# A change to a kernel

A Trainium2 kernel in raw Bass. Each change is traced through the code before it is run; then its result is given, and at the end why.

## The inputs

From the reference program:

~~~python
D_MODEL = 1024
BATCH = 1
SEQ = 512
DEPTH = 2
DEC_BATCH = 8
DEC_SEQ = 1
PAST_LEN = 2048
PAGE_SIZE = 128
N_A_LAYERS = DEPTH // 2
N_B_LAYERS = DEPTH - N_A_LAYERS
SSM_GROUP = 16
SSM_GROUPS = D_MODEL // SSM_GROUP
SSM_STATE = 64
DT_MIN = 0.001
DT_MAX = 0.1
N_HEADS = 16
QK_NOPE = 64
QK_ROPE = 32
V_HEAD = 64
Q_LORA = 512
KV_LORA = 256
ROPE_THETA = 10000.0
Q_BLOCK = 128
SM_SCALE = 1.0 / math.sqrt(QK_NOPE + QK_ROPE)
NEG_INF = -1e30
PEER_HEADS = 8
N_KEYS = 128
N_EXPERTS = N_KEYS * N_KEYS
PEER_D_KEY = 256
PEER_TOPK = 16
PEER_TOKEN_BLOCK = 128
EPS = 1e-6
kernel_name = "yoco_s5_mla_peer_adaln_step"
~~~

The reference program's inputs, by name, type and shape:

~~~text
x_prompt: float32 [1, 512, 1024]
x_sample: float32 [8, 1, 1024]
state_ssm_re: float32 [1, 8, 64, 64]
state_ssm_im: float32 [1, 8, 64, 64]
cache_kv_latent: float32 [160, 128, 256]
cache_k_rope: float32 [160, 128, 32]
page_table: int32 [8, 16]
c_prompt: float32 [1, 1024]
c_sample: float32 [8, 1024]
w_mod: float32 [2, 1024, 6144]
b_mod: float32 [2, 6144]
g_norm: float32 [2, 2, 1024]
ssm_a_re: float32 [1, 64, 64]
ssm_a_im: float32 [1, 64, 64]
ssm_log_dt: float32 [1, 64]
ssm_b_re: float32 [1, 64, 64, 16]
ssm_b_im: float32 [1, 64, 64, 16]
ssm_c_re: float32 [1, 64, 16, 64]
ssm_c_im: float32 [1, 64, 16, 64]
ssm_d: float32 [1, 1024]
ssm_w_glu: float32 [1, 1024, 2048]
w_mod_kv: float32 [1024, 2048]
b_mod_kv: float32 [2048]
g_kv_norm: float32 [1024]
w_dkv: float32 [1024, 256]
g_ckv: float32 [256]
w_kr: float32 [1024, 32]
w_ukv: float32 [256, 16, 128]
w_dq: float32 [1, 1024, 512]
g_cq: float32 [1, 512]
w_uq: float32 [1, 512, 1536]
w_o: float32 [1, 1024, 1024]
peer_w_q: float32 [2, 1024, 2048]
peer_keys: float32 [2, 8, 2, 128, 128]
peer_u: float32 [2, 16384, 1024]
peer_v: float32 [2, 16384, 1024]
w_mod_final: float32 [1024, 2048]
b_mod_final: float32 [2048]
g_final: float32 [1024]
~~~

## The kernel

This version passes the check below. Parts that the changes do not touch are left out, as marked.

~~~python
from contextlib import ExitStack
import numpy as np
import concourse.bass as bass
from concourse import mybir
F32 = mybir.dt.float32
I32 = mybir.dt.int32
U32 = mybir.dt.uint32
ALU = mybir.AluOpType
ACT = mybir.ActivationFunctionType
AX = mybir.AxisListType
P = 128
D = 1024
KD = D // P
SEQ = 512
NTILE = SEQ // P
NB = 8
NC9 = 1 + NB
EPS = 1e-6
G = 64
GP = 16
N = 64
TC = 8
CH = SEQ // TC
UC = CH + 2 * NB
RG = 16
PH = 8
# ... lines 27 to 30 left out
RING = 6
SGRP = 8
NH = 16
NOPE = 64
ROPE = 32
QKD = NOPE + ROPE
VH = 64
QL = 512
KVL = 256
PAST = 2048
SM_SCALE = QKD ** -0.5
# ... lines 42 to 47 left out
def program(nc, a):
    with ExitStack() as ctx:
        sem_names = {}
        def sem(name):
            sem_names[name] = ctx.enter_context(nc.semaphore(name))
            return sem_names[name]
        ARENA = 53200
        arena = ctx.enter_context(nc.sbuf_tensor("arena", [P, ARENA], F32))
        psum = ctx.enter_context(nc.psum_tensor("psum", [P, 8, 512], F32))
        def at(off, n, p0=0, p1=P):
            assert off + n <= ARENA, (off, n)
            return arena[p0:p1, off:off + n]
# ... lines 60 to 70 left out
        IDENT = o; o += P
        IOTA = o; o += TOPK
        SEL = o; o += NB
        EYE = o; o += 32
        SILU = o; o += KD * NC9
        ONES = o; o += 16
        STAT = o; o += 64
        MODB = o; o += 2 * MB
        LAMT = o; o += 8 * (G // 2)
# ... lines 80 to 83 left out
        R32_END = o
# ... lines 85 to 105 left out
        ident = at(IDENT, P)
# ... lines 107 to 144 left out
        stat = at(STAT, 64)
# ... lines 146 to 243 left out
        PMOD = o; o += 6 * D
# ... lines 245 to 256 left out
        DOTS = LAMT
# ... lines 258 to 387 left out
        KVC = KVL + ROPE
        o = FIXED_END
        WDKV = o; o += KD * KVC
# ... lines 391 to 395 left out
        SMASK = o; o += NB * NB
        SUB = o; o += 1 + NB
        GCKV = o; o += KVL
        GCQ = o; o += QL
        assert o <= KEYS + 2 * PH * P
        KT = WDKV
        WO = KT + NH * SEQ
        assert WO + KD * D <= o
        QTM = o; o += NH * SEQ
        VV = o; o += NTILE * NH * VH
        WKT = VV
        WK = o; o += 2 * NH * NOPE
        WV = o; o += 2 * NH * VH
        CKVT = o; o += 2 * (SEQ + NB)
        KRT = o; o += SEQ + NB
        KVR = o; o += 2 * KVC
# ... lines 412 to 443 stand in the diff
        kt_ = at(KT, NH * SEQ).rearrange("p (h t) -> p h t", h=NH)
# ... lines 445 to 460 stand in the diff
        s_mm1 = sem("attention_mods_loaded")
        s_mmr = sem("attention_mods_ready")
        s_hin = sem("attention_inputs_ready")
# ... lines 464 to 467 left out
        s_tlc = sem("latent_transposes_copied")
# ... lines 469 to 483 left out
        s_ktr = sem("rotary_keys_spread")
# ... lines 485 to 491 left out
        s_pv = sem("head_outputs")
        s_on = sem("head_outputs_scaled")
        s_ot = sem("outputs_transposed")
        s_otc = sem("output_transposes_copied")
# ... lines 496 to 515 stand in the diff
        FMODS = PMOD
        FOUT = HTR
        def out_no(t):
# ... lines 519 to 521 left out
        def _(sp):
# ... lines 523 to 525 left out
            def mod_loads(first, last, places):
# ... lines 527 to 617 left out
            def peer_tiles(layer, x_in, xs_in, x_out, xs_out, meanwhile=None):
# ... lines 619 to 625 left out
                def store(t):
                    b = t % 5
                    sp.wait_ge(s_xn, out_no(t) + layer)
                    dst = x_out[P * b:P * (b + 1)] if b < 4 else xs_out
# ... lines 630 to 679 left out
            def mod_rows(rows, done):
                r = slice(0, 1) if rows == P else slice(1, NC9)
                for m, c0 in ((0, 12 * D), (2, 6 * D)):
                    src = mod_dram[r, c0:c0 + 2 * D]
                    sp.dma_start(at(MMOD + m * D, 2 * D, 0, rows), src.partition_broadcast(P) if rows == P
                                 else src).then_inc(done, 16)
            def attention_weights():
                sp.wait_ge(s_pq, 20)
                sp.wait_ge(s_ps, 20)
                for dst, src in ((WDKV, "w_dkv"), (WDQ, "w_dq"), (WUQ, "w_uq"), (CSN, "rope_mask")):
                    n_ = a[src].shape[1]
                    sp.dma_start(at(dst, n_), a[src]).then_inc(s_mw, 16)
                sp.dma_start(at(SUB + 1, NB).bitcast(I32), a["pages"]).then_inc(s_mw, 16)
                sp.dma_start(at(GCKV, KVL), a["g_ckv"].partition_broadcast(P)).then_inc(s_mw, 16)
                sp.dma_start(at(GCQ, QL), a["g_cq"].partition_broadcast(P)).then_inc(s_mw, 16)
                mod_rows(P, s_mw)
            def attention_sync():
                def gains(rows):
                    sp.dma_start(at(MHT, D, 0, rows), a["g_kv_norm"].partition_broadcast(rows)).then_inc(s_mm1, 16)
# ... lines 699 to 708 left out
                for dst, src, rows in ((WK, "w_k", P), (WV, "w_v", P), (WKT, "w_kt", NOPE)):
                    n_ = a[src].shape[1]
                    sp.dma_start(at(dst, n_, 0, rows), a[src]).then_inc(s_lw, 16)
                for j in range(5):
# ... lines 713 to 721 left out
                    sp.dma_start(kd, kvr[:, 0:KVL]).then_inc(s_kvs[j % 2], 16)
                    sp.dma_start(rd, kvr[:, KVL:KVC]).then_inc(s_kvs[j % 2], 16)
# ... lines 724 to 728 left out
                sp.dma_start(at(WO, KD * D), a["w_o"]).then_inc(s_mw, 16)
                sp.dma_start(at(MH, D), mod_dram[0:1, 8 * D:9 * D].partition_broadcast(P)).then_inc(s_mw, 16)
                sp.dma_start(at(MH + D, D, 0, NB), mod_dram[1:NC9, 8 * D:9 * D]).then_inc(s_mw, 16)
                for j in range(5):
                    if j == 2 or j == 3 or j == 4:
                        sp.wait_ge(s_rst[j % 2], row_no(STORES, "residual", j - 2))
                    else:
                        sp.wait_ge(s_hin, 10)
                    src = x2_dram[P * j:P * (j + 1)] if j < 4 else x2s_dram
# ... lines 738 to 744 stand in the diff
                peer_keys(1)
                sp.wait_ge(s_yy, 5)
                attention_store(4)
# ... lines 748 to 750 left out
            def attention_store(j):
                sp.wait_ge(s_x3, j + 1)
                dst = x3_dram[P * j:P * (j + 1)] if j < 4 else x3s_dram
                sp.dma_start(dst, at(MX + (j % 2) * D, D, 0, rows5(j))).then_inc(s_rst[j % 2], 16)
# ... lines 755 to 760 left out
        def _(pool):
            n = [0]
            def link(ins):
                n[0] += 1
                ins.then_inc(pool_step, 1)
                pool.wait_ge(pool_step, n[0])
            pool.memset(ones, 1.0).then_inc(s_const, 1)
            pool.wait_ge(s_tabs, 1)
            shape = [P, G, GP]
# ... lines 770 to 786 left out
            def gather(t, m, ix):
# ... lines 788 to 791 left out
                pool.indirect_dma_start(ring[r], None, a[f"peer_uv{t // 5}"],
                                        bass.IndirectOffsetOnAxis(ap=ix, axis=0)).then_inc(landed[r], 16)
            def peer_gathers(layer):
                for t in range(5 * layer, 5 * layer + 4):
                    idx = at(IDXP + (t % 2) * P, P).bitcast(I32)
# ... lines 797 to 800 left out
                ixs = at(IXS, SGRP).bitcast(I32)
# ... lines 802 to 804 left out
            def attention_pool():
                pool.wait_ge(s_tqh, 5)
                pool.wait_ge(s_tlc, 10)
                pool.tensor_copy(kt_[NOPE:QKD], at(KRT, SEQ, NOPE, QKD).unsqueeze(1).to_broadcast([ROPE, NH, SEQ])
# ... lines 809 to 826 stand in the diff
        @block.scalar
        def _(act):
            n = [0]
            def link(ins):
                n[0] += 1
                ins.then_inc(act_step, 1)
                act.wait_ge(act_step, n[0])
            act.wait_ge(s_in, 32)
            act.activation(at(U2 + NPAR, KD * NC9), at(SILU, KD * NC9), ACT.Exp, scale=-1.0).then_inc(s_silu, 1)
            act.wait_ge(s_par, 16)
            act.activation(small[0], log_dt, ACT.Exp).then_inc(s_dt, 1)
# ... lines 838 to 840 left out
            act.activation(small[7], small[6], ACT.Sin, scale=-1.0, bias=stat[:, 60:61]).then_inc(s_sin, 1)
            def mod_evac(first, last):
# ... lines 843 to 860 left out
            act.activation(at(MINB, D, 0, NB), at(TMP + D, D, 0, NB), ACT.Square,
                           accum_out=stat[0:NB, 4:5]).then_inc(s_sq, 1)
            act.wait_ge(s_ms, 1)
            act.activation(stat[:, 8:13], stat[:, 8:13], ACT.Sqrt).then_inc(s_rt, 1)
            for key in [k for k in ROUNDS if WHO[k[0]] == "A"]:
# ... lines 866 to 868 left out
                ps = half(no)
# ... lines 870 to 889 left out
            for gp in range(2):
                act.activation(hxv[0:64, gp], hpv[64 * gp:64 * gp + 64, 0], ACT.Copy).then_inc(s_hx, 1)
# ... lines 892 to 896 left out
            for j in range(5):
                rows = P if j < 4 else NB
# ... lines 899 to 901 left out
                act.activation(zt[j % 2][:, :, 0:rows],
                               psum[:, 2 * (j % 2):2 * (j % 2) + 2, :].rearrange(
                                   "p b (k t) -> p (b k) t", k=4)[:, :, 0:rows], ACT.Copy).then_inc(s_zc, 1)
# ... lines 905 to 911 left out
            def peer_squares(t):
                R = rows_of(t)
                act.wait_ge(s_rld[t % 2], row_no(LOADS, f"peer{t // 5}", t % 5))
                act.activation(psum[0:R, 4:6, :].rearrange("p b n -> p (b n)"), at(XT + (t % 2) * D, D, 0, R), ACT.Square,
                               accum_out=stat[0:R, t % 2:t % 2 + 1]).then_inc(s_sq, 1)
# ... lines 917 to 983 left out
            def final_squares(t):
                j, R = t - 5, rows_of(t)
                act.wait_ge(s_xn, out_no(t))
                act.activation(psum[0:R, 4:6, :].rearrange("p b n -> p (b n)"), at(HT + (t % 2) * D, D, 0, R), ACT.Square,
                               accum_out=stat[0:R, 40 + j:41 + j]).then_inc(s_sq, 1)
            def final_roots(t):
                j, R = t - 5, rows_of(t)
                act.wait_ge(s_ms, norm_no("final", j))
                act.activation(stat[0:R, 45 + j:46 + j], stat[0:R, 45 + j:46 + j], ACT.Sqrt).then_inc(s_rt, 1)
# ... lines 993 to 1018 left out
            def input_squares(j):
# ... lines 1020 to 1023 left out
                act.activation(at(OTT, D, 0, R), x, ACT.Square, accum_out=stat[0:R, 16:17]).then_inc(s_sq, 1)
                act.wait_ge(s_ms, norm_no("attention", j))
                act.activation(stat[0:R, 17:18], stat[0:R, 17:18], ACT.Sqrt).then_inc(s_rt, 1)
            def input_copies(j):
                R = rows5(j)
                for m, (ready, done) in enumerate(((s_tx, s_txc),) * 2):
# ... lines 1030 to 1032 left out
                    act.activation(mht[m][:, :, 0:R], psum[:, 2 * m:2 * m + 2, :].rearrange(
                        "p b (k t) -> p (b k) t", k=4)[:, :, 0:R], ACT.Copy).then_inc(done, 1)
            def latent_squares(j):
                R = rows5(j)
                act.wait_ge(s_pr, 2 * j + 1)
                link(act.activation(at(OTT, KVL, 0, R), psum[0:R, 4, 0:KVL], ACT.Square,
                                    accum_out=stat[0:R, 18:19]))
                act.wait_ge(s_pr, 2 * j + 2)
                act.activation(at(OTT, QL, 0, R), psum[0:R, 5, 0:QL], ACT.Square,
                               accum_out=stat[0:R, 19:20]).then_inc(s_lsq, 1)
                act.wait_ge(s_lmn, j + 1)
                act.activation(stat[0:R, 20:22], stat[0:R, 20:22], ACT.Sqrt).then_inc(s_lrt, 1)
            def latent_copies(j):
# ... lines 1046 to 1053 left out
                act.activation(at(MCQT, QL).rearrange("p (k t) -> p k t", k=4)[:, :, 0:R],
                               psum[:, 7, :].rearrange("p (k t) -> p k t", k=4)[:, :, 0:R], ACT.Copy
                               ).then_inc(s_tlc, 1)
                act.wait_ge(s_q, j + 1)
                act.activation(at(MQ, NH * QKD, 0, R), psum[0:R, 0:3, :].rearrange("p b n -> p (b n)"), ACT.Copy
                               ).then_inc(s_qc, 1)
                act.wait_ge(s_tqh, j + 1)
                dst = qtm[0:QKD, :, cols] if j < 4 else qts[0:QKD]
                act.activation(dst, psum[0:QKD, 0:4, :].rearrange("p b (h t) -> p (b h) t", h=4)[:, :, 0:R],
                               ACT.Copy).then_inc(s_tqhc, 1)
            def attention_act():
                input_squares(0)
                input_copies(0)
                for j in range(5):
                    if j < 4:
                        input_squares(j + 1)
                    latent_squares(j)
                    if j < 4:
# ... lines 1072 to 1078 stand in the diff
                    act.wait_ge(s_ktp, h // 2 + 1)
                    act.activation(kt_[0:NOPE, h, :], psum[0:NOPE, h // 2 % 4, :], ACT.Copy).then_inc(s_kta, 1)
                for n_ in range(NTILE * NH):
                    i, h = divmod(n_, NH)
# ... lines 1083 to 1085 left out
                        act.wait_ge(s_T, n_ - 1)
                    act.activation(at(PP + (n_ % 2) * SEQ, w), psum[:, n_ % 2, 0:w], ACT.Exp, scale=SM_SCALE,
                                   bias=stat[:, 32 + n_ % 2:33 + n_ % 2], accum_out=at(SUMS + n_ % 16, 1)
                                   ).then_inc(s_e2, 1)
# ... lines 1090 to 1105 stand in the diff
                act.wait_ge(s_ot, j + 1)
# ... lines 1107 to 1120 stand in the diff
        @block.vector
        def _(dve):
            n = [0]
            def link(ins):
                n[0] += 1
                ins.then_inc(vec, 1)
                dve.wait_ge(vec, n[0])
            def tt(out, x, y, op):
                link(dve.tensor_tensor(out, x, y, op))
# ... lines 1130 to 1185 left out
            shape = [P, G, GP]
# ... lines 1187 to 1219 left out
            for gp in range(2):
                rows = slice(64 * gp, 64 * gp + 64)
# ... lines 1222 to 1253 left out
            for r in range(NR):
                no = round_no[("i", r)]
                dve.wait_ge(s_mm, no + 1)
                ps = half(no)[:, :, 0:4 * UC].rearrange("p b (g c) -> p b g c", g=4)
                for k in range(2):
                    for gp in range(2):
                        src = ps[64 * k:64 * k + 64, :, gp:4:2, :]
                        rows = slice(64 * gp, 64 * gp + 64)
# ... lines 1262 to 1428 left out
            def expert_dot(t, m):
# ... lines 1430 to 1436 left out
                dve.scalar_tensor_tensor(out=u, in0=u, scalar=1.0, in1=h, op0=ALU.mult, op1=ALU.mult,
                                         accum_out=at(DOTS + (t % 2) * 2 * P + m, 1)).then_inc(s_dots, 1)
# ... lines 1439 to 1460 left out
            def final_norm(t):
# ... lines 1462 to 1467 left out
                if j == 4:
                    dve.wait_ge(s_mm1, 96 + 48)
                    sc = at(mods + D, D, 0, R)
# ... lines 1471 to 1482 left out
            def peer_dve(layer):
                t0 = 5 * layer
                dve.wait_ge(s_pmod, 48 * (layer + 1))
                for m in (1, 4):
                    R = P if m == 1 else NB
                    sc = at(PMOD + m * D, D, 0, R)
# ... lines 1489 to 1537 left out
            def attention_inputs(j):
# ... lines 1539 to 1544 left out
                dve.tensor_scalar(st, stat[0:R, 16:17], 1.0 / D, EPS, ALU.mult, ALU.add).then_inc(s_ms, 1)
# ... lines 1546 to 1553 left out
            def latents_and_rotations(j):
# ... lines 1555 to 1566 left out
                m_ = ROPE // 2
                t = rotate(psum[0:R, 4, KVL:KVL + m_], psum[0:R, 4, KVL + m_:KVC], csn[0:R, j, 0], csn[0:R, j, 1],
                           [R, m_])
                tt(kvr[:, KVL:KVL + m_], t[0], t[1], ALU.subtract)
                dve.tensor_tensor(kvr[:, KVL + m_:KVC], t[2], t[3], ALU.add).then_inc(s_kvr, 1)
                dve.scalar_tensor_tensor(out=at(MCQ, QL, 0, R), in0=psum[0:R, 5, 0:QL], scalar=stat[0:R, 21:22],
                                         in1=at(GCQ, QL, 0, R), op0=ALU.mult, op1=ALU.mult).then_inc(s_kvr, 1)
                dve.wait_ge(s_qc, j + 1)
                q3 = at(MQ, NH * QKD, 0, R).rearrange("p (h n) -> p h n", h=NH)
                x1, x2 = q3[:, :, NOPE:NOPE + m_], q3[:, :, NOPE + m_:QKD]
                shape = [R, NH, m_]
                cos, sin = (csn[0:R, j, i].unsqueeze(1).to_broadcast(shape) for i in range(2))
                dve.wait_ge(s_kvr, 2 * j + 2)
                t = rotate(x1, x2, cos, sin, shape)
                tt(x1, t[0], t[1], ALU.subtract)
                dve.tensor_tensor(x2, t[2], t[3], ALU.add).then_inc(s_qr, 1)
# ... lines 1583 to 1590 stand in the diff
                for j in range(5):
# ... lines 1592 to 1597 stand in the diff
                dve.wait_ge(s_ql, 1)
                for i in range(NTILE):
                    dve.wait_ge(s_vp, i + 1)
                    dve.tensor_copy(vv[:, i, :], psum[:, 4 + 2 * (i % 2):6 + 2 * (i % 2), :].rearrange(
                        "p b n -> p (b n)")).then_inc(s_vc, 1)
                for n_ in range(NTILE * NH + 1):
                    if n_ < NTILE * NH:
# ... lines 1605 to 1607 left out
                        nm = stat[:, 32 + n_ % 2:33 + n_ % 2]
                        if n_ >= 2:
                            dve.wait_ge(s_e2, n_ - 1)
                        link(dve.tensor_reduce(nm, psum[:, n_ % 2, 0:w], AX.X, ALU.max))
                        dve.tensor_scalar(nm, nm, -SM_SCALE, None, ALU.mult).then_inc(s_nm, 1)
                    if n_ >= 1:
# ... lines 1614 to 1617 left out
                        if m >= 2:
                            dve.wait_ge(s_pv, m - 1)
                        dve.tensor_copy(at(PTT + (m % 2) * SEQ, w), psum[:, 2 + m % 2, 0:w]).then_inc(s_Tc, 1)
                        if h % 8 == 1 and m > 8:
                            head_scale(m // 8 - 1)
                        if h == 2 and i:
# ... lines 1624 to 1679 stand in the diff
                dve.wait_ge(s_e2, 8 * (u + 1))
                link(dve.reciprocal(sm, sm))
                if u >= 2 and u % 2 == 0:
                    dve.wait_ge(s_ot, u // 2)
                dve.tensor_tensor(at(OO + 512 * (u % 2), 512).rearrange("p (h n) -> p h n", h=8),
                                  psum[:, 4 + u % 2, :].rearrange("p (h n) -> p h n", h=8),
                                  sm.unsqueeze(2).to_broadcast([P, 8, VH]), ALU.mult).then_inc(s_on, 1)
            def attention_out(j):
# ... lines 1688 to 1693 left out
                y = at(MHT, D, 0, R)
                tt(y, psum[0:R, 6:8, :].rearrange("p b n -> p (b n)"), ga, ALU.mult)
                dve.tensor_tensor(x, x, y, ALU.add).then_inc(s_x3, 1)
# ... lines 1697 to 1700 left out
        def _(pe):
# ... lines 1702 to 1724 left out
            for no, (kind, r) in enumerate(ROUNDS):
                if no >= 2:
                    wait_copied(pe, ROUNDS[no - 2])
                ps = half(no)
# ... lines 1729 to 1746 left out
                for gl in range(RG):
                    g = RG * r + gl
                    bank, slot = gl // 4, gl % 4
                    last = slot == 3
# ... lines 1751 to 1768 left out
            for j in range(5):
                rows = P if j < 4 else NB
# ... lines 1771 to 1851 left out
            def expert_value(t, m):
# ... lines 1853 to 1857 left out
                if t % 5 < 4:
                    for c in range(2):
                        for i in range(4):
                            rows = slice(32 * i, 32 * i + 32)
# ... lines 1862 to 1940 left out
            def attention_pe():
# ... lines 1942 to 1978 left out
                pe.wait_ge(s_ktr, 1)
                pe.wait_ge(s_vc, NTILE)
                for n_ in range(NTILE * NH + 2):
                    if n_ < NTILE * NH:
# ... lines 1983 to 1988 left out
                        pe.matmul(psum[:, n_ % 2, P * i:w], ident, at(MASK, P), start=False, stop=True,
                                  skip_group_check=True).then_inc(s_S, 1)
                    if 1 <= n_ <= NTILE * NH:
# ... lines 1992 to 1995 left out
                        for k in range(m // NH + 1):
                            ins = pe.transpose(psum[:, 2 + m % 2, P * k:P * (k + 1)],
                                               at(PP + (m % 2) * SEQ + P * k, P), ident)
                        ins.then_inc(s_T, 1)
                    if n_ >= 2:
# ... lines 2001 to 2006 left out
                        for k in range(i + 1):
                            ins = pe.matmul(psum[:, 4 + u % 2, VH * (m % 8):VH * (m % 8 + 1)],
                                            at(PTT + (m % 2) * SEQ + P * k, P), vv[:, k, VH * h:VH * (h + 1)],
                                            start=(k == 0), stop=(k == i))
                        ins.then_inc(s_pv, 1)
# ... lines 2012 to 2084 stand in the diff
                if j:
                    pe.wait_ge(s_x3, j)
                for k in range(KD):
                    ins = pe.transpose(psum[:, 6 + k // 4, P * (k % 4):P * (k % 4) + R], at(OO + P * k, P, 0, R),
                                       ident[0:R, 0:R])
# ... lines 2090 to 2156 left out
def kernel(**inputs):
# ... lines 2158 to 2163 left out
    outs = {"out_ssm_p": (P, G), "out_ssm_s": (P, G * NB), "out_kv_p": (SEQ, KVL), "out_kr_p": (SEQ, ROPE),
            "out_kv_s": (NB, KVL), "out_kr_s": (NB, ROPE), "out_y_p": (SEQ, D), "out_y_s": (NB, D)}
    for n, shape in outs.items():
# ... lines 2167 to 2174 left out
~~~

## The check

Each version is built for the chip and then run in the instruction-level simulator with its race detector on. The run must end, and the outputs must be finite and agree with the reference within bounds. A version can fail by a data race, a semaphore race, a deadlock, NaN or inf, wrong values, a read of memory that it has not written, or a refusal by the build. The simulator fills memory that was never written with NaN and refuses most reads of bytes that still belong to an earlier tile.

## Change 1, to the kernel above

~~~diff
--- before.py
+++ after.py
@@ -412,32 +412,44 @@
         MX = o; o += 2 * D
         MH = o; o += 2 * D
         MHT = o; o += 2 * D
-        MCQ = o; o += QL
-        MCQT = o; o += QL
-        MQ = o; o += NH * QKD
-        SC1 = MCQ
         PP = o; o += 2 * SEQ
         PTT = o; o += 2 * SEQ
         OO = o; o += D
         OTT = o; o += D
-        QTS = o; o += NH * NB
-        QLT = o; o += 2 * NB * NH
-        SUMS = o; o += 32
-        PTS = o; o += 17 * NH
-        OL = o; o += KVL
+        QTS = LAMT
+        QLT = QTS + NH * NB
+        SUMS = QLT + 2 * NB * 32
+        assert SUMS + 32 <= R32_END
         OLT = o; o += 2 * NH * NB
-        RT = o; o += 1
+        MCQ = o; o += QL
+        MCQT = o; o += QL
+        MQ = o; o += NH * QKD
+        o = MCQ + KVL * 16
         assert o <= ARENA, o
         ROWK = KVL * 16
         ROWR = ROPE * 16
-        CK = [QTM, QTM + ROWK + ROWR]
-        SC0 = QTM + 2 * (ROWK + ROWR)
-        NKEY = PAST + NB
-        assert SC0 + NKEY <= WK and NKEY <= 2 * QL + NH * QKD
-        SCS = [SC0, SC1]
+        CK = [MCQ, QTM, QTM + ROWK + ROWR]
+        CKR = [MHT + D, CK[1] + ROWK, CK[2] + ROWK]
+        KRS = QTM + 2 * (ROWK + ROWR)
+        PB = KRS + 2 * 512
+        PTB = PB + 2 * 512
+        ACC = PTB + 2 * 512
+        assert ACC + NB * KVL <= WV
         KTS = KT
-        KRTS = KT + 2 * PAST
-        assert KRTS + PAST <= WO
+        assert KTS + 2 * 2 * PAST <= WO
+        QRZ = PP
+        o = PTT
+        NM = o; o += NB
+        LSUM = o; o += NB
+        SNEW = o; o += 8 * 32
+        NMN = o; o += 32
+        MNB = o; o += 32
+        EX = o; o += 5 * 32
+        LT = o; o += P
+        LS = o; o += 32
+        SW = o; o += NB * NH
+        WNM = o; o += NB * NH
+        assert o <= PTT + 2 * SEQ
         wdkv = at(WDKV, KD * KVC).rearrange("p (k n) -> p k n", k=KD)
         wdq = at(WDQ, KD * QL).rearrange("p (k n) -> p k n", k=KD)
         wuq = at(WUQ, (QL // P) * NH * QKD).rearrange("p (k n) -> p k n", k=QL // P)
@@ -445,16 +457,19 @@
         wo = at(WO, KD * D).rearrange("p (k n) -> p k n", k=KD)
         qtm = at(QTM, NH * SEQ).rearrange("p (h t) -> p h t", h=NH)
         qts = at(QTS, NH * NB).rearrange("p (h b) -> p h b", h=NH)
-        qlt = at(QLT, 2 * NB * NH).rearrange("p (c b h) -> p c b h", c=2, b=NB)
+        qlt = at(QLT, 2 * NB * 32).rearrange("p (c b h) -> p c b h", c=2, b=NB)
         vv = at(VV, NTILE * NH * VH).rearrange("p (i n) -> p i n", i=NTILE)
         wkt = at(WKT, NH * KVL, 0, NOPE).rearrange("p (h c) -> p h c", h=NH)
         wk = at(WK, 2 * NH * NOPE).rearrange("p (c n) -> p c n", c=2)
         wv = at(WV, 2 * NH * VH).rearrange("p (c n) -> p c n", c=2)
         ckvt = at(CKVT, 2 * (SEQ + NB)).rearrange("p (c t) -> p c t", c=2)
         csn = at(CSN, 5 * ROPE).rearrange("p (i k m) -> p i k m", i=5, k=2)
-        kts = at(KTS, 2 * PAST).rearrange("p (c t) -> p c t", c=2)
-        krts = at(KRTS, PAST)
-        pts = at(PTS, 17 * NH).rearrange("p (r h) -> p r h", r=17)
+        kts = [at(KTS + i * 2 * PAST, 2 * PAST).rearrange("p (c t) -> p c t", c=2) for i in range(2)]
+        krs = [at(KRS + i * 512, 512) for i in range(2)]
+        pb = [at(PB + i * 512, 512) for i in range(2)]
+        ptb = [at(PTB + i * 512, 512) for i in range(2)]
+        acc = at(ACC, NB * KVL).rearrange("p (b c) -> p b c", b=NB)
+        qrz = at(QRZ, NB * P).rearrange("p (b j h) -> p b j h", b=NB, j=4)
         olt = at(OLT, 2 * NH * NB).rearrange("p (c h b) -> p c h b", c=2, h=NH)
         mht = [at(MHT + i * D, D).rearrange("p (k t) -> p k t", k=KD) for i in range(2)]
         s_mw = sem("attention_weights_loaded")
@@ -496,20 +511,23 @@
         s_yy = sem("output_products")
         s_x3 = sem("attention_out_ready")
         s_pix = sem("page_rows_ready")
-        s_ck = [sem(f"cache_rows_landed{i}") for i in range(2)]
+        s_ck = [sem(f"cache_rows_landed{i}") for i in range(3)]
+        s_qz = sem("latent_query_pads_cleared")
+        s_rz = sem("rotary_query_pads_cleared")
+        s_rq = sem("rotary_queries_placed")
         s_ct = sem("cache_rows_transposed")
         s_cta = sem("cache_transposes_copied_by_scalar")
         s_ctv = sem("cache_transposes_copied_by_vector")
+        s_sn = sem("new_token_scores")
+        s_snr = sem("new_token_scores_ready")
         s_cs = sem("sample_scores")
-        s_csc = sem("sample_scores_copied")
         s_cnm = sem("sample_maximum_ready")
         s_ce = sem("sample_probabilities_ready")
         s_cT = sem("sample_probabilities_transposed")
         s_cTc = sem("sample_transposes_copied")
         s_cpv = sem("sample_latent_outputs")
-        s_col = sem("sample_latent_outputs_scaled")
-        s_cot = sem("sample_outputs_transposed")
-        s_coc = sem("sample_output_transposes_copied")
+        s_col = sem("sample_latent_outputs_copied")
+        s_mg = sem("merge_steps")
         s_os = sem("sample_head_outputs")
         def rows5(j):
             return P if j < 4 else NB
@@ -738,7 +756,7 @@
                     sp.dma_start(at(MX + (j % 2) * D, D, 0, rows5(j)), src).then_inc(s_rld[j % 2], 16)
                     if j >= 1:
                         attention_store(j - 1)
-                sp.wait_ge(s_csc, 5 * NB)
+                sp.wait_ge(s_cs, NB)
                 peer_weights(1, 0)
                 peer_weights(1, 1)
                 sp.wait_ge(s_cpv, NB)
@@ -809,18 +827,19 @@
                                  ).then_inc(s_ktr, 1)
                 rows = at(SUB + 1, NB).bitcast(I32)
                 pool.wait_ge(s_pix, 1)
-                pool.wait_ge(s_pv, NTILE * NH)
                 for b in range(NB):
-                    if b >= 2:
-                        pool.wait_ge(s_cpv, b - 1)
-                        pool.wait_ge(s_ct, 4 * (b - 1))
-                    ck = CK[b % 2]
+                    if b == 1:
+                        pool.wait_ge(s_pv, NTILE * NH)
+                        pool.memset(at(QRZ, NB * P), 0.0).then_inc(s_rz, 1)
+                    if b >= 3:
+                        pool.wait_ge(s_cpv, b - 2)
+                    ck = CK[b % 3]
                     pool.indirect_dma_start(at(ck, ROWK), None, a["cache_kv"],
                                             bass.IndirectOffsetOnAxis(ap=rows[:, b:b + 1], axis=0)
-                                            ).then_inc(s_ck[b % 2], 16)
-                    pool.indirect_dma_start(at(ck + ROWK, ROWR), None, a["cache_kr"],
+                                            ).then_inc(s_ck[b % 3], 16)
+                    pool.indirect_dma_start(at(CKR[b % 3], ROWR), None, a["cache_kr"],
                                             bass.IndirectOffsetOnAxis(ap=rows[:, b:b + 1], axis=0)
-                                            ).then_inc(s_ck[b % 2], 16)
+                                            ).then_inc(s_ck[b % 3], 16)
             peer_gathers(0)
             attention_pool()
             peer_gathers(1)
@@ -1072,7 +1091,8 @@
                         input_copies(j + 1)
                     latent_copies(j)
                 act.wait_ge(s_ql, 1)
-                act.activation(qlt.rearrange("p c b h -> p c h b"),
+                act.wait_ge(s_qz, 1)
+                act.activation(qlt[:, :, :, 0:NH].rearrange("p c b h -> p c h b"),
                                psum[:, 5, 0:2 * NH * NB].rearrange("p (c h b) -> p c h b", c=2, h=NH), ACT.Copy
                                ).then_inc(s_qlc, 1)
                 for h in range(0, NH, 2):
@@ -1090,16 +1110,21 @@
                     if h == 1 and i:
                         out_copy_act(i - 1)
                 out_copy_act(3)
-                for b in range(NB + 1):
-                    if b < NB:
-                        for q in (0, 2):
-                            cache_copies(act, b, q)
-                    if b >= 1:
-                        c = b - 1
-                        sc = at(SCS[c % 2], NKEY, 0, NH)
-                        act.wait_ge(s_cnm, c + 1)
-                        act.activation(sc, sc, ACT.Exp, scale=SM_SCALE, bias=stat[0:NH, 34 + c % 2:35 + c % 2],
-                                       accum_out=stat[0:NH, 36 + c % 2:37 + c % 2]).then_inc(s_ce, 1)
+                for n_ in range(9):
+                    cache_copy(0, n_)
+                for b in range(NB):
+                    act.wait_ge(s_cnm, b + 1)
+                    if b >= 2:
+                        act.wait_ge(s_cT, b - 1)
+                    act.activation(pb[b % 2], psum[:, 4 + b % 2, :], ACT.Exp, scale=SM_SCALE,
+                                   bias=at(NM + b, 1), accum_out=at(LSUM + b, 1)).then_inc(s_ce, 1)
+                    if b + 1 < NB:
+                        for n_ in range(9):
+                            cache_copy(b + 1, n_)
+                    act.wait_ge(s_cpv, b + 1)
+                    act.activation(acc[:, b, :], psum[:, 7, 0:KVL], ACT.Copy).then_inc(s_col, 1)
+                act.wait_ge(s_mg, 2)
+                act.activation(at(EX, 5 * 32, 0, NB), at(EX, 5 * 32, 0, NB), ACT.Exp).then_inc(s_mg, 1)
                 out_copy_act(4)
             def out_copy_act(j):
                 R = rows5(j)
@@ -1107,14 +1132,15 @@
                 act.activation(at(OTT, D).rearrange("p (k t) -> p k t", k=KD)[:, :, 0:R],
                                psum[:, 6:8, :].rearrange("p b (k t) -> p (b k) t", k=4)[:, :, 0:R], ACT.Copy
                                ).then_inc(s_otc, 1)
-            def cache_copies(eng, b, q):
-                cache_copy(eng, b, q, eng.activation, s_cta)
-            def cache_copy(eng, b, q, copy, done):
-                eng.wait_ge(s_ct, 4 * b + q + 1)
-                if b:
-                    eng.wait_ge(s_cs, 5 * b)
-                link(copy(kts[:, :, 512 * q:512 * (q + 1)], psum[:, 2 * (q % 2):2 * (q % 2) + 2, :], ACT.Copy))
-                copy(krts[NOPE:QKD, 512 * q:512 * (q + 1)], psum[0:ROPE, 4 + q % 2, :], ACT.Copy).then_inc(done, 1)
+            def cache_copy(b, n_):
+                group = 9 * b + n_
+                if group % 2:
+                    return
+                act.wait_ge(s_ct, group + 1)
+                if b >= 2:
+                    act.wait_ge(s_cs, b - 1)
+                dst = kts[b % 2][:, n_ % 2, 512 * (n_ // 2):512 * (n_ // 2 + 1)] if n_ < 8 else krs[b % 2]
+                act.activation(dst, psum[:, group % 4, :], ACT.Copy).then_inc(s_cta, 1)
             peer_act(0)
             attention_act()
             peer_act(1)
@@ -1583,8 +1609,8 @@
             def attention_dve():
                 dve.wait_ge(s_mw, 144)
                 pages = at(SUB + 1, NB)
-                link(dve.tensor_copy(at(OL, NB), pages.bitcast(I32)))
-                dve.tensor_scalar(pages.bitcast(I32), at(OL, NB), 8.0, at(SUB, 1), ALU.mult, ALU.add
+                link(dve.tensor_copy(at(PTT, NB), pages.bitcast(I32)))
+                dve.tensor_scalar(pages.bitcast(I32), at(PTT, NB), 8.0, at(SUB, 1), ALU.mult, ALU.add
                                   ).then_inc(s_pix, 1)
                 attention_mods(P, 1)
                 attention_inputs(0)
@@ -1592,6 +1618,7 @@
                     if j < 4:
                         attention_inputs(j + 1)
                     latents_and_rotations(j)
+                dve.memset(at(QLT, 2 * NB * 32), 0.0).then_inc(s_qz, 1)
                 for h in range(1, NH, 2):
                     dve.wait_ge(s_ktp, h // 2 + 1)
                     dve.tensor_copy(kt_[0:NOPE, h, :], psum[NOPE:P, h // 2 % 4, :]).then_inc(s_ktv, 1)
@@ -1624,56 +1651,82 @@
                             attention_out(i - 1)
                 head_scale(7)
                 attention_out(3)
-                for b in range(NB + 1):
-                    if b < NB:
-                        for q in range(4):
-                            if q % 2:
-                                cache_copy(b, q)
-                            if q:
-                                sample_scores(b, q - 1)
-                        sample_scores(b, 3)
-                        sample_scores(b, 4)
-                        sc = at(SCS[b % 2], NKEY, 0, NH)
-                        nm = stat[0:NH, 34 + b % 2:35 + b % 2]
-                        dve.wait_ge(s_csc, 5 * (b + 1))
-                        link(dve.tensor_reduce(nm, sc, AX.X, ALU.max))
-                        dve.tensor_scalar(nm, nm, -SM_SCALE, None, ALU.mult).then_inc(s_cnm, 1)
-                    if b >= 1:
-                        c = b - 1
-                        dve.wait_ge(s_cT, c + 1)
-                        ps = psum[:, 6, 0:17 * NH].rearrange("p (r h) -> p r h", r=17)
-                        link(dve.tensor_copy(pts[:, 0:16], ps[:, 0:16]))
-                        dve.tensor_copy(pts[0:NB, 16], ps[0:NB, 16]).then_inc(s_cTc, 1)
-                        sm = stat[0:NH, 36 + c % 2:37 + c % 2]
-                        dve.wait_ge(s_ce, c + 1)
-                        link(dve.reciprocal(sm, sm))
-                        dve.wait_ge(s_cpv, c + 1)
-                        dve.tensor_scalar(at(OL, KVL, 0, NH), psum[0:NH, 7, 0:KVL], sm, None, ALU.mult
-                                          ).then_inc(s_col, 1)
-                        dve.wait_ge(s_cot, c + 1)
-                        dve.tensor_copy(olt[:, :, :, c], psum[:, 7, KVL:KVL + 2 * NH].rearrange(
-                            "p (c h) -> p c h", c=2)).then_inc(s_coc, 1)
+                dve.wait_ge(s_rz, 1)
+                for j in range(4):
+                    dve.tensor_copy(qrz[32 * j:32 * j + 32, :, j, 0:NH],
+                                    qts[NOPE:QKD].rearrange("p h b -> p b h")).then_inc(s_rq, 1)
+                for n_ in range(9):
+                    cache_copy(0, n_)
+                new_scores()
+                for b in range(NB):
+                    dve.wait_ge(s_cs, b + 1)
+                    link(dve.tensor_reduce(at(NM + b, 1), psum[:, 4 + b % 2, :], AX.X, ALU.max))
+                    dve.tensor_scalar(at(NM + b, 1), at(NM + b, 1), -SM_SCALE, None, ALU.mult).then_inc(s_cnm, 1)
+                    if b + 1 < NB:
+                        for n_ in range(5):
+                            cache_copy(b + 1, n_)
+                    dve.wait_ge(s_cT, b + 1)
+                    if b >= 2:
+                        dve.wait_ge(s_cpv, b - 1)
+                    dve.tensor_copy(ptb[b % 2], psum[:, 6, :]).then_inc(s_cTc, 1)
+                    if b + 1 < NB:
+                        for n_ in range(5, 9):
+                            cache_copy(b + 1, n_)
+                merge()
                 dve.wait_ge(s_os, 1)
                 dve.wait_ge(s_ot, 4)
                 dve.tensor_copy(at(OO, D, 0, NB), psum[0:NB, 0:2, :].rearrange("p b n -> p (b n)")).then_inc(s_on, 1)
                 attention_out(4)
-            def cache_copy(b, q):
-                dve.wait_ge(s_ct, 4 * b + q + 1)
-                if b:
-                    dve.wait_ge(s_cs, 5 * b)
-                link(dve.tensor_copy(kts[:, :, 512 * q:512 * (q + 1)], psum[:, 2 * (q % 2):2 * (q % 2) + 2, :]))
-                dve.tensor_copy(krts[NOPE:QKD, 512 * q:512 * (q + 1)], psum[0:ROPE, 4 + q % 2, :]).then_inc(s_ctv, 1)
-            def sample_scores(b, q):
-                m = 5 * b + q
-                dve.wait_ge(s_cs, m + 1)
-                if b >= 2 and q == 0:
-                    dve.wait_ge(s_cT, b - 1)
-                sc = at(SCS[b % 2], NKEY, 0, NH)
-                if q < 4:
-                    dve.tensor_copy(sc[:, 512 * q:512 * (q + 1)], psum[0:NH, 6 + m % 2, :]).then_inc(s_csc, 1)
-                else:
-                    dve.tensor_tensor(sc[:, PAST:NKEY], psum[0:NH, 6 + m % 2, 0:NB],
-                                      at(SMASK + NB * b, NB, 0, NH), ALU.add).then_inc(s_csc, 1)
+            def cache_copy(b, n_):
+                group = 9 * b + n_
+                if group % 2 == 0:
+                    return
+                dve.wait_ge(s_ct, group + 1)
+                if b >= 2:
+                    dve.wait_ge(s_cs, b - 1)
+                dst = kts[b % 2][:, n_ % 2, 512 * (n_ // 2):512 * (n_ // 2 + 1)] if n_ < 8 else krs[b % 2]
+                dve.tensor_copy(dst, psum[:, group % 4, :]).then_inc(s_ctv, 1)
+            def new_scores():
+                shape = [NB, NB, 32]
+                own = at(SNEW, 8 * 32, 0, NB).rearrange("p (b h) -> p b h", b=NB)
+                nmn = at(NMN, 32, 0, NB)
+                dve.wait_ge(s_sn, 1)
+                tt(own, psum[0:NB, 6, 0:256].rearrange("p (b h) -> p b h", b=NB),
+                   ident[0:NB, 0:NB].unsqueeze(2).to_broadcast(shape), ALU.mult)
+                link(dve.tensor_reduce(nmn, own.rearrange("p b h -> p h b"), AX.X, ALU.add))
+                dve.tensor_scalar(nmn, nmn, -SM_SCALE, None, ALU.mult).then_inc(s_snr, 1)
+            def merge():
+                by_group = "p (g h) -> p g h"
+                groups = [NB, 4, 32]
+                mn, ls, nmn = at(MNB, 32, 0, NB), at(LS, 32, 0, NB), at(NMN, 32, 0, NB)
+                ex, own = at(EX, 128, 0, NB), at(EX + 128, 32, 0, NB)
+                lt = at(LT, 128, 0, NB)
+                dve.wait_ge(s_mg, 1)
+                nmt, lmt = psum[0:NB, 4, 0:P], psum[0:NB, 4, P:2 * P]
+                link(dve.tensor_reduce(mn, nmt.rearrange("p (g h) -> p h g", g=4), AX.X, ALU.min))
+                dve.wait_ge(s_snr, 1)
+                tt(mn, mn, nmn, ALU.min)
+                tt(own, mn, nmn, ALU.subtract)
+                dve.tensor_tensor(ex.rearrange(by_group, g=4), mn.unsqueeze(1).to_broadcast(groups),
+                                  nmt.rearrange(by_group, g=4), ALU.subtract).then_inc(s_mg, 1)
+                dve.wait_ge(s_mg, 3)
+                tt(lt, ex, lmt, ALU.mult)
+                link(dve.tensor_reduce(ls, lt.rearrange("p (g h) -> p h g", g=4), AX.X, ALU.add))
+                tt(ls, ls, own, ALU.add)
+                link(dve.reciprocal(ls, ls))
+                dve.tensor_tensor(ex.rearrange(by_group, g=4), ex.rearrange(by_group, g=4),
+                                  ls.unsqueeze(1).to_broadcast(groups), ALU.mult).then_inc(s_mg, 1)
+                tt(own, own, ls, ALU.mult)
+                tt(at(WNM, NB * NH, 0, NB).rearrange("p (b h) -> p b h", b=NB),
+                   ident[0:NB, 0:NB].unsqueeze(2).to_broadcast([NB, NB, NH]),
+                   own[:, 0:NH].unsqueeze(1).to_broadcast([NB, NB, NH]), ALU.mult)
+                dve.wait_ge(s_mg, 5)
+                dve.tensor_tensor(at(SW, NB * NH).rearrange("p (b h) -> p b h", b=NB),
+                                  psum[:, 5, 0:NB].unsqueeze(2).to_broadcast([P, NB, NH]),
+                                  at(EYE, NH).unsqueeze(1).to_broadcast([P, NB, NH]), ALU.mult).then_inc(s_mg, 1)
+                dve.wait_ge(s_mg, 7)
+                dve.tensor_copy(olt, psum[:, 4, 0:2 * NB * NH].rearrange("p (c b h) -> p c h b", c=2, b=NB)
+                                ).then_inc(s_mg, 1)
             def head_scale(u):
                 sm = at(SUMS + 8 * (u % 2), 8)
                 dve.wait_ge(s_pv, 8 * (u + 1))
@@ -2012,73 +2065,92 @@
                         if h == 0 and i:
                             project(i - 1)
                 project(3)
-                for b in range(NB + 1):
-                    if b < NB:
-                        ck = CK[b % 2]
-                        pe.wait_ge(s_ck[b % 2], 32 * (b // 2 + 1))
-                        for q in range(5):
-                            if q < 4:
-                                pe.wait_ge(s_ctv if q % 2 else s_cta, 2 * b + q // 2) if 2 * b + q // 2 else None
-                                for c in range(2):
-                                    for r in range(4):
-                                        pe.transpose(psum[:, 2 * (q % 2) + c, P * r:P * (r + 1)],
-                                                     at(ck + (4 * q + r) * KVL + P * c, P), ident)
-                                for r in range(4):
-                                    ins = pe.transpose(psum[0:ROPE, 4 + q % 2, P * r:P * (r + 1)],
-                                                       at(ck + ROWK + (4 * q + r) * ROPE, ROPE), ident)
-                                ins.then_inc(s_ct, 1)
-                            if q:
-                                cache_scores(b, q - 1)
-                        cache_scores(b, 4)
-                    if b >= 1:
-                        c_ = b - 1
-                        sc = at(SCS[c_ % 2], NKEY, 0, NH)
-                        pe.wait_ge(s_ce, c_ + 1)
-                        pe.wait_ge(s_csc, 5 * min(b + 1, NB))
-                        for r in range(17):
-                            n_ = P if r < 16 else NB
-                            ins = pe.transpose(psum[0:n_, 6, NH * r:NH * (r + 1)], sc[:, P * r:P * r + n_],
-                                               ident[0:NH, 0:NH])
-                        ins.then_inc(s_cT, 1)
-                        pe.wait_ge(s_cTc, c_ + 1)
-                        if c_:
-                            pe.wait_ge(s_coc, c_)
-                        ck = CK[c_ % 2]
-                        for r in range(16):
-                            pe.matmul(psum[0:NH, 7, 0:KVL], pts[:, r, :], at(ck + r * KVL, KVL), start=(r == 0),
-                                      stop=False)
-                        pe.matmul(psum[0:NH, 7, 0:KVL], pts[0:NB, 16, :], at(KVR, KVL, 0, NB), start=False,
-                                  stop=True).then_inc(s_cpv, 1)
-                        pe.wait_ge(s_col, c_ + 1)
-                        for c in range(2):
-                            ins = pe.transpose(psum[:, 7, KVL + NH * c:KVL + NH * (c + 1)],
-                                               at(OL + P * c, P, 0, NH), ident[0:NH, 0:NH])
-                        ins.then_inc(s_cot, 1)
-                pe.wait_ge(s_coc, NB)
+                for n_ in range(9):
+                    cache_turn(0, n_)
+                pe.wait_ge(s_x3, 4)
+                pe.wait_ge(s_rq, 4)
+                for c in range(2):
+                    pe.matmul(psum[0:NB, 6, 0:256], ckvt[:, c, SEQ:SEQ + NB], qlt[:, c].rearrange("p b h -> p (b h)"),
+                              start=(c == 0), stop=False)
+                pe.matmul(psum[0:NB, 6, 0:256], at(KRT + SEQ, NB, NOPE, QKD), qrz[NOPE:QKD, :, 2, :],
+                          start=False, stop=True).then_inc(s_sn, 1)
+                for b in range(NB):
+                    cache_scores(b)
+                    if b + 1 < NB:
+                        for n_ in range(5):
+                            cache_turn(b + 1, n_)
+                    pe.wait_ge(s_ce, b + 1)
+                    if b == 0:
+                        pe.wait_ge(s_snr, 1)
+                    else:
+                        pe.wait_ge(s_cTc, b)
+                    for j in range(4):
+                        ins = pe.transpose(psum[:, 6, P * j:P * (j + 1)], pb[b % 2][:, P * j:P * (j + 1)], ident)
+                    ins.then_inc(s_cT, 1)
+                    if b + 1 < NB:
+                        for n_ in range(5, 9):
+                            cache_turn(b + 1, n_)
+                    pe.wait_ge(s_cTc, b + 1)
+                    if b:
+                        pe.wait_ge(s_col, b)
+                    for j in range(4):
+                        for g in range(4):
+                            ins = pe.matmul(psum[32 * g:32 * g + 32, 7, 0:KVL],
+                                            ptb[b % 2][:, P * j + 32 * g:P * j + 32 * g + 32],
+                                            at(CK[b % 3] + (4 * g + j) * KVL, KVL), start=(j == 0), stop=(j == 3))
+                    ins.then_inc(s_cpv, 1)
+                pe.wait_ge(s_cnm, NB)
+                pe.transpose(psum[0:NB, 4, 0:P], at(NM, NB), ident)
+                pe.transpose(psum[0:NB, 4, P:2 * P], at(LSUM, NB), ident).then_inc(s_mg, 1)
+                pe.wait_ge(s_mg, 4)
+                pe.transpose(psum[:, 5, 0:NB], at(EX, P, 0, NB), ident[0:NB, 0:NB]).then_inc(s_mg, 1)
+                pe.wait_ge(s_mg, 6)
+                pe.wait_ge(s_col, NB)
+                for c in range(2):
+                    for b in range(NB):
+                        out = psum[:, 4, (c * NB + b) * NH:(c * NB + b + 1) * NH]
+                        pe.matmul(out, acc[:, b, P * c:P * (c + 1)], at(SW + b * NH, NH), start=True, stop=False)
+                        ins = pe.matmul(out, at(KVR + P * c, P, 0, NB), at(WNM + b * NH, NH, 0, NB),
+                                        start=False, stop=True)
+                ins.then_inc(s_mg, 1)
+                pe.wait_ge(s_mg, 8)
                 for h in range(NH):
                     for c in range(2):
                         ins = pe.matmul(psum[0:NB, h // 8, VH * (h % 8):VH * (h % 8 + 1)], olt[:, c, h, :],
                                         wv[:, c, VH * h:VH * (h + 1)], start=(c == 0), stop=(c == 1))
                 ins.then_inc(s_os, 1)
                 project(4)
-            def cache_scores(b, q):
-                m = 5 * b + q
-                if m >= 2:
-                    pe.wait_ge(s_csc, m - 1)
-                if m == 0:
-                    pe.wait_ge(s_x3, 4)
-                if q == 0 and b >= 2:
-                    pe.wait_ge(s_coc, b - 1)
-                if q < 4:
-                    pe.wait_ge(s_ctv if q % 2 else s_cta, 2 * b + q // 2 + 1)
-                    keys_, rot = (kts[:, :, 512 * q:512 * (q + 1)], krts[NOPE:QKD, 512 * q:512 * (q + 1)])
-                    out = psum[0:NH, 6 + m % 2, :]
-                else:
-                    keys_, rot = ckvt[:, :, SEQ:SEQ + NB], at(KRT + SEQ, NB, NOPE, QKD)
-                    out = psum[0:NH, 6 + m % 2, 0:NB]
+            def cache_turn(b, n_):
+                group = 9 * b + n_
+                ck = CK[b % 3]
+                if n_ == 0:
+                    pe.wait_ge(s_ck[b % 3], 32 * (b // 3 + 1))
+                if group >= 4:
+                    pe.wait_ge(s_ctv if group % 2 else s_cta, (group - 4) // 2 + 1)
+                for j in range(4):
+                    if n_ < 8:
+                        rows = at(ck + (4 * (n_ // 2) + j) * KVL + P * (n_ % 2), P)
+                    else:
+                        rows = at(CKR[b % 3] + j * P, P)
+                    ins = pe.transpose(psum[:, group % 4, P * j:P * (j + 1)], rows, ident)
+                ins.then_inc(s_ct, 1)
+            def cache_scores(b):
+                last = 9 * b + 8
+                pe.wait_ge(s_cta, last // 2 + 1)
+                pe.wait_ge(s_ctv, (last + 1) // 2)
+                if b >= 2:
+                    pe.wait_ge(s_ce, b - 1)
+                outs = [psum[32 * g:32 * g + 32, 4 + b % 2, :] for g in range(4)]
                 for c in range(2):
-                    pe.matmul(out, qlt[:, c, b, :], keys_[:, c], start=(c == 0), stop=False)
-                pe.matmul(out, qts[NOPE:QKD, :, b], rot, start=False, stop=True).then_inc(s_cs, 1)
+                    for g in range(4):
+                        pe.matmul(outs[g], qlt[:, c, b, :], kts[b % 2][:, c, 512 * g:512 * (g + 1)], start=(c == 0),
+                                  stop=False, skip_group_check=True)
+                for j in range(4):
+                    for g in range(4):
+                        ins = pe.matmul(outs[g][:, P * j:P * (j + 1)], qrz[:, b, j, :],
+                                        krs[b % 2][:, P * g:P * (g + 1)], start=False, stop=(j == 3),
+                                        skip_group_check=True)
+                ins.then_inc(s_cs, 1)
             def project(j):
                 R = rows5(j)
                 pe.wait_ge(s_on, 2 * (j + 1) if j < 4 else 9)
~~~

### Trace

1. Hunks in order.
 - Layout: QTS, QLT and SUMS move to LAMT; MCQ moves to the end and is reused as `CK[0]`. CKR, KRS, PB, PTB and ACC are new, QRZ lies on PP, and small tables lie in PTT.
 - Views: `qlt` padded to 32 heads, `kts` and `krs` doubled.
 - Semaphores: three `s_ck`; new `s_qz`, `s_rz`, `s_rq`, `s_sn`, `s_snr`, `s_mg`; `s_csc`, `s_cot`, `s_coc` go.
 - SP: the wait becomes `s_cs, NB`.
 - Pool: three cache slots, the first gather moved earlier, QRZ cleared.
 - ACT, DVE, PE: page scratch moves to PTT; the sample attention is rewritten around 9 transpose groups per sample, packed scores in banks 4/5, transposes in bank 6, values in bank 7, and a final merge.

2. Layout sums. From QTM: 8192 of queries, 4096 of VV, then WK at +12288. `KRS = QTM + 2 * (ROWK + ROWR)` is +9216, PB +10240, PTB +11264, ACC +12288. ACC takes 8·256 = 2048 and ends exactly at WV. KTS takes 2·2·2048 = 8192 and ends exactly at WO. The PTT tables sum to 8+8+256+32+32+160+128+32+128+128 = 912 of 1024. QTS+QLT+SUMS is 128+512+32 = 672 from LAMT, beyond LAMT's own 256. What follows it is in left-out lines; the printed assert only bounds it by R32_END. The arena total also rests on left-out sizes; the tail grows from 3505 to 4096 floats, with an assert.

3. Does the early gather b=0 overwrite live data? MCQ, MCQT and MQ occupy the first 2560 floats of `CK[0]`. Pool has waited `s_tqh, 5` and `s_tlc, 10`. Head transposes of tile 4 read MQ after the query product read MCQT, so these users are finished. `CKR[0] = MHT + D` is the second half of MHT; tile 4's projections precede those head transposes, and `attention_out` uses only `at(MHT, D, 0, R)`, the first half. The overlap closes.

4. Gathers b=1 and 2 land on QTM and the first 1024 of VV. `pool.wait_ge(s_pv, NTILE * NH)` = 64 stands before b=1, so prompt scores and head products have read them. The same wait covers PP before the QRZ memset. At b=3, `s_cpv >= 1` frees slot 0; at b=7, `s_cpv >= 5` means sample 4 is done, slot 1. PE waits 32·(b//3+1) for two DMAs of 16 each: b=0:32, b=3:64, b=7:96. The next pair for a slot starts only after that slot was consumed, so no partial counts mix.

5. Transpose groups: b=0 has 0..8, b=1 has 9..17, b=7 has 63..71; banks are group%4. ACT takes even groups, DVE odd. PE at group 4 waits `s_cta >= 1`, at 5 `s_ctv >= 1`, at 13 `s_ctv >= 5` (odd groups 1,3,5,7,9), at 71 `s_ctv >= 34` (group 67 is the 34th odd). `cache_scores(0)` waits 5 and 4; scores(7) wait 36 and 36. These are exact. Overwriting `kts[b % 2]` at b=2 waits `s_cs >= 1`, sample 0's scores.

6. Could the staggered copies deadlock at b=0? PE runs scores(0), then groups 9..13. Group 13 needs DVE's group 9, which DVE copies after `s_cnm` 1 and group 9's transposes. ACT does exp (`s_ce` 1), then groups 10, 12, 14, 16. PE transposes to bank 6, signals `s_cT` 1, runs 14..17; 14 needs ACT's 10, 15 needs DVE's 11, 17 needs DVE's 13. DVE copies ptb and continues with 15 and 17; ACT finishes 16 and then waits `s_cpv` 1, which PE can reach. At b=7 no further groups exist. The chain is live.

7. Entry to the banks. Banks 0..3: the last value product waited for the probability transpose copy, and the transpose waited for exp. Banks 4/5: `project(3)` waits `s_on, 8`. Banks 6/7: `pe.wait_ge(s_x3, 4)` precedes the new-token matmul. PE then waits `s_rq, 4`; DVE gets there through `s_rz`, which Pool gives after `s_pv` 64, independent of this wait.

8. Reuse inside the loop. Bank 4+b%2 at b=2 waits `s_ce >= 1`; the maximum precedes exp through `s_cnm`. Bank 6: b=0 waits `s_snr`, later b waits `s_cTc >= b`. Bank 7 waits `s_col >= b`. `pb` at b=2 waits `s_cT >= 1`, `ptb` waits `s_cpv >= 1`. Each old reader has a line.

9. Is the packed accumulation valid? Each `outs[g]` is one 32-partition quadrant. Per quadrant there is one start at c=0; everything after uses start=False. The Trainium skill's PSUM page gives clearing per bank × quadrant, so the four interleaved groups do not erase each other. Bank 7's four value groups are separated likewise. They carry no `skip_group_check`; the granularity of that check is not printed, so it is a residual risk.

10. Arithmetic of the index map. Group g column 128j+p is row 4g+j of partition p. `krs` puts row 4j'+i at partitions 32i, block j'; scores use `krs[:, P*g:P*(g+1)]` with `qrz[:, b, j]` nonzero at 32j, hence row 4g+j. Values use `(4 * g + j) * KVL`. These agree. The new-token rotary term takes partitions 64..95 and j=2, the matching quadrant. Pad heads are cleared by the QLT memset (`s_qz`) and the QRZ memset.

11. DVE reading QTS is a new access: `dve.wait_ge(s_ql, 1)` came earlier, after PE used QTS. NM and SNEW on PTT follow the last head product through `s_cs` or `s_sn`.

12. Merge: s_mg runs PE 1, DVE 2, ACT 3, DVE 4, PE 5, DVE 6, PE 7, DVE 8, each increment after a wait on its predecessor. Bank 4 held sample 6, whose exp finished before `s_ce` 8. `ex = mn - nmt` is scale·(m−M), nonpositive; sums are positive, so the reciprocal is finite. Each DVE tensor_tensor has at most one PSUM input. SW needs EYE to repeat every 32 partitions; its filling is left out. Bank 4's 16 outputs are each a start followed at once by its accumulate, so a later bit clear harms no open sum.

13. Removed waits on SP: `s_cs, NB` means PE read all `kts`, so weights may land over KT (their addresses are left out). Keys after `s_cpv, NB` follow the last gather's index read; the asserts place later merge data beyond them.

14. Is the matmul with moving `qrz[NOPE:QKD, :, 2, :]` ([32, 8, 32]) into a flat 256 legal? Element counts agree and the stride is regular; whether the builder insists on equal rank is not shown.

15. Weighing: no printed line gives a race, deadlock or bad index. The riskiest access is the early gather into `CK[0]`, closed by `pool.wait_ge(s_tqh, 5)`. Residual doubts are the LAMT neighbours, EYE's pattern, the group check and the builder's shape checks. The forecast is that the version passes.

Verdict before the run: it passes the check (chance of passing: 70 in 100).

### Result

The version failed with a data race.

~~~text
RaceCondition: Serialization hazard (Pool instruction with Q7 core 0 reading SBUF partitions 64-79 then Pool instruction with Q7 core 4 reading SBUF partitions 64-79): the earlier instruction is Pool instruction #553 and engine Pool is only synchronized with Pool instructions through #32 when the current instruction issues; two Q7 cores both reading, or both writing, the same 16 SBUF partitions at the same time can corrupt data and hang the Pool engine (seen on trn2 hardware). Make the Pool engine wait for the earlier instruction's completion before it issues the current one.
Earlier instruction:
I-2638 :  PL TensorCopy wait:S[latent_transposes_copied]>=10 out=[dt.float32@arena_set+3406928:[[53200, 32], [1, 8192]]] in=[dt.float32@arena_set+3442121:[[53200, 32], [0, 16], [1, 512]]]  update:S[rotary_keys_spread]++1
Current instruction:
I-2642 :  PL DMACopy out=[dt.float32@arena_set+48913:[[53200, 128], [1, 4096]]] in=[dt.float32@cache_kv_set:[[4096, 1280], [1, 4096]], dt.int32@arena_set+19121:[[53200, 128], [1, 1]], R[Pool_last_index_2640]] queue=qPoolDynamic mode=Copy oob_is_err=True cce_op=AluOpType.bypass single_packet=False ant_dge_precooked=False  update:S[cache_rows_landed0]+=16
~~~

## Trying a fix

The earlier instruction, #553, is the Pool `tensor_copy` of `KRT` into `kt_[NOPE:QKD]`. Its operand starts at partition 64, and a Pool compute instruction counts its Q7 cores from there, so core 0 reads partitions 64-79. The current one is the first `indirect_dma_start` from `cache_kv`; it reads the indices on all 128 partitions, with core 4 on 64-79. The copy signals `s_ktr`, but Pool never waits for it; `s_pix` comes from DVE before the attention starts. Formerly `pool.wait_ge(s_pv, NTILE * NH)` stood before every gather, and PE reached `s_pv` only after `s_ktr`. Moving that wait under `b == 1` exposed gather 0. The repair must make Pool wait for the copy's completion before gather 0; `s_ktr` gives this directly and keeps the early gather. The `QRZ` memset and later gathers stay behind `s_pv`.

~~~diff
--- before.py
+++ after.py
@@ -828,4 +828,5 @@
                 rows = at(SUB + 1, NB).bitcast(I32)
                 pool.wait_ge(s_pix, 1)
+                pool.wait_ge(s_ktr, 1)
                 for b in range(NB):
                     if b == 1:
~~~

The only increment of `s_ktr` is on the copy issued just before, so a wait for 1 completes without PE and adds no cycle. Every gather then starts after the copy's reads and writes. Later Pool operands here start at partition 0, so their core mapping agrees. What remains is a second fault hidden by the early stop: the `LAMT` neighbours, the pattern of `EYE`, or left-out peer addresses. Passing seems more likely than not. Chance of passing: 77 in 100.

The patched version passed the check.

The run confirms that making Pool wait on `s_ktr` before gather 0 is enough for the check; the patched version was not run on a chip. It cures the fault, since the copy's completion now precedes every gather. What it gives up is any overlap of the copy with gather 0; the other early-gather and three-slot changes stay.

## Why change 1 failed

Consecutive Pool instructions are no barrier between Q7 cores, as the Trainium skill's GPSIMD page says. Where different cores in two of them both read, or both write, the same 16 partitions, or one writes bytes that the other reads or writes, a wait for the earlier one's completion or an explicit drain must come before Pool issues the later one. Before the change, the `s_pv` wait carried the copy's completion through PE.

A chip is exposed too: the message reports corruption and hangs seen on trn2. Harm on a given run is possible, not certain.

The trace in hindsight. Step 15 is false in "no printed line gives a race": a race was left on Pool, and the verdict fell with it. Step 4's statements hold, but it treated the moved `s_pv` wait only as protection for bytes: "prompt scores and head products have read them". Step 3 likewise cleared the b=0 gather by overlap with MCQ and MHT alone, and step 15 called it closed by `pool.wait_ge(s_tqh, 5)`. None of the three listed what else the moved wait had ordered, or asked which Q7 cores the rotary-key copy and the gather put on the same partitions.

Step 13 is also wrong in "the asserts place later merge data beyond them": `assert o <= KEYS + 2 * PH * P` only bounds the start of `QTM` from above, and no printed assert keeps the end of the keys below the merge data. The passing run reported no fault there.

The counts in steps 4 and 5 recheck as stated, and the patched version leaves them alone.

To carry over. When a wait on Pool is moved past an instruction, list which earlier Pool instructions it ordered through other engines. For each such pair, map Q7 cores from each operand's start partition. Require a wait for the earlier one's completion, directly or through another engine, or an explicit drain, where different cores both read or both write the same 16 partitions, or where one writes bytes that the other reads or writes.
